# A change to a kernel

A Trainium2 kernel in raw Bass. Each change is traced through the code before it is run; then its result is given, and at the end why.

## The inputs

From the reference program:

~~~python
D_MODEL = 1024
BATCH = 1
SEQ = 256
DEPTH = 2
MEM_LEN = 256
BRANCH_W = D_MODEL
NH_M = 4
DV_M = BRANCH_W // NH_M
DQK_M = DV_M // 2
MLSTM_CHUNK = 64
CONV_K = 4
SGU_GROUPS = 4
SGU_CHUNK = 128
D_SGU = BRANCH_W
NH_X = 4
DH_X = BRANCH_W // NH_X
N_BRANCH = 3
DFF = 256 * ((8 * D_MODEL // 3 + 255) // 256)
N_NORMS = 7
EPS = 1e-6
NEG_INIT = -1e30
W_IN_SIZES = (2 * NH_M * DQK_M, NH_M * DV_M, NH_M * DV_M, NH_M, NH_M, D_SGU, D_SGU, NH_X * DH_X, N_BRANCH * BRANCH_W)
W_IN_COLS = sum(W_IN_SIZES)
GRID_W = 64
CTX_LEN = 256
NORM_EPS = 1e-6
FFN_DIM = 4 * D_MODEL
HEAD_DIM = 64
RWKV_DIM = D_MODEL // 2
RWKV_HEADS = RWKV_DIM // HEAD_DIM
DECAY_LORA = 64
AAA_LORA = 64
GATE_LORA = 128
RWKV_COLS = 3 * RWKV_DIM + DECAY_LORA + AAA_LORA + GATE_LORA
RWKV_GN_EPS = 64e-5
DIFF_V = 2 * HEAD_DIM
DIFF_HEADS = (D_MODEL // 2) // DIFF_V
DIFF_QK = DIFF_HEADS * 2 * HEAD_DIM
DIFF_COLS = 2 * DIFF_QK + DIFF_HEADS * DIFF_V
HYB_IN = RWKV_COLS + DIFF_COLS
Q_BLOCK = 128
def setup_inputs(seed=0):
    out = dict(first_inputs(seed))
    for name, value in second_inputs(seed + 1).items():
        if name != "x":
            out[name + "_2"] = value
    return out
def setup_inputs(seed=0):
    import zlib
    import numpy as np
    out = dict(_drawn_inputs(seed))
    spreads = {}
    factors = {'b_i': 8.0, 'norm_f_g_2': 3.006}
    for name, (base, spread) in spreads.items():
        noise = np.random.default_rng([zlib.crc32(name.encode()), seed]).standard_normal(out[name].shape)
        drawn = base * np.exp(spread * noise) if base else spread * noise
        out[name] = jnp.asarray(drawn.astype(out[name].dtype))
    for name, factor in factors.items():
        out[name] = (out[name] * factor).astype(out[name].dtype)
    return out
~~~

## The kernel

This version passes the check below. Parts that the changes do not touch are left out, as marked.

~~~python
import itertools
import math
from contextlib import ExitStack
import concourse.bass as bass
import numpy as np
from concourse import mybir
F32 = mybir.dt.float32
F32R = mybir.dt.float32r
ALU = mybir.AluOpType
ACT = mybir.ActivationFunctionType
AX = mybir.AxisListType.X
P = 128
D = 1024
# ... lines 14 to 29 left out
class Core:
# ... lines 31 to 36 left out
        self.lo_made = ctx.enter_context(nc.semaphore("weights_lo_made"))
# ... lines 38 to 41 left out
        self.multiplied = ctx.enter_context(nc.semaphore("units_multiplied"))
# ... lines 43 to 56 left out
        self.ps = ctx.enter_context(nc.psum_tensor("banks", [P, 8, BANK], F32))
# ... lines 58 to 66 left out
        self.taken_apart = ctx.enter_context(nc.semaphore("modulations_taken"))
# ... lines 68 to 165 left out
    def hi_unit(self, s, u, chunk, unit, x=None):
# ... lines 167 to 169 left out
        if x is not None:
            last = s.activation(self.stage_hi(u, x), x, ACT.Copy)
        last.then_inc(self.hi_made, 1)
    def lo_unit(self, v, u, unit, x=None):
# ... lines 174 to 176 left out
        if x is not None:
# ... lines 178 to 183 left out
    def split_unit(self, source, shape, x=None):
# ... lines 185 to 191 left out
        def _(s):
# ... lines 193 to 196 left out
            if x is not None:
# ... lines 198 to 200 left out
        def _(v):
            v.wait_ge(self.hi_made, n + 1)
            last = v.tensor_tensor(lo, raw, hi.bitcast(F32), ALU.subtract)
            if x is not None:
# ... lines 205 to 216 left out
    def gemm(self, count, source, shape, product, take_scalar, take_vector, after_scalar=False,
# ... lines 218 to 222 left out
        def empty_by_scalar(s, chunk, half):
            s.wait_ge(self.multiplied, chunk * UNITS + (m0 + 2 + UNITS))
            last = take_scalar(chunk, (half + h0) % 2, s)
            if last is None:
# ... lines 227 to 229 left out
        def empty_by_vector(v, chunk, half):
# ... lines 231 to 234 left out
            if last is None:
# ... lines 236 to 616 left out
def narrow(c):
    return c.x_t_split[:, :, SEQ:2 * SEQ], c.x_t_split[:, :, 0:SEQ]
def wide(c, tokens):
    return c.work_split[:, :, 0:tokens], c.x_t_split[:, :, 0:tokens]
def rows_stage(split):
    return split[:, 0:4, :].rearrange("p (s h) t -> p s h t", s=2)
def make_constants(c):
    c.ident = c.sb("identity", [P, P])
    c.ones = c.sb("ones", [P, P])
    c.upto = c.sb("mask_row_upto_column", [P, P])
    c.onward = c.sb("mask_row_from_column_on", [P, P])
    c.after = c.sb("mask_row_after_column", [P, NT, SEQ])
    c.future = c.sb("minus_big_where_key_after_query", [P, NT, SEQ])
    @c.block.gpsimd
    def _(g):
        g.wait_ge(c.steps_done, c.steps)
        g.memset(c.ident[:, :], 0.0).then_inc(c.steps_done, 1)
    c.steps += 1
    @c.block.gpsimd
    def _(g):
        g.wait_ge(c.steps_done, c.steps)
        g.affine_select(out=c.ident[:, :], in_=c.ident[:, :], compare_op=ALU.not_equal, fill=1.0, base=0,
                        pattern=[[-1, P]], channel_multiplier=1).then_inc(c.steps_done, 1)
    c.steps += 1
    @c.block.tensor
    def _(pe):
        pe.wait_ge(c.steps_done, c.steps)
    @c.block.gpsimd
    def _(g):
        g.memset(c.ones[:, :], 1.0)
        g.memset(c.upto[:, :], 1.0)
        g.memset(c.onward[:, :], 1.0)
        g.memset(c.after[:, :, :], 1.0)
        g.memset(c.future[:, :, :], 0.0).then_inc(c.steps_done, 1)
    c.steps += 1
    @c.block.gpsimd
    def _(g):
        g.wait_ge(c.steps_done, c.steps)
        g.affine_select(out=c.upto[:, :], in_=c.upto[:, :], compare_op=ALU.is_ge, fill=0.0, base=0,
                        pattern=[[1, P]], channel_multiplier=-1)
        g.affine_select(out=c.onward[:, :], in_=c.onward[:, :], compare_op=ALU.is_ge, fill=0.0, base=0,
                        pattern=[[-1, P]], channel_multiplier=1)
        g.affine_select(out=c.after[:, :, :], in_=c.after[:, :, :], compare_op=ALU.is_gt, fill=0.0, base=0,
                        pattern=[[P, NT], [-1, SEQ]], channel_multiplier=1)
        g.affine_select(out=c.future[:, :, :], in_=c.future[:, :, :], compare_op=ALU.is_ge, fill=-1e30,
                        base=0, pattern=[[P, NT], [-1, SEQ]], channel_multiplier=1).then_inc(c.steps_done, 1)
    c.steps += 1
def copy_halves(c, dst):
    def scalar(i, half, s):
        last = None
        for n in dst.scalar:
            last = s.activation(dst.place(i, n), dst.bank(half * 4 + n), ACT.Copy)
        return last
    def vector(i, half, v):
        last = None
        for n in dst.vector:
            last = v.tensor_copy(dst.place(i, n), dst.bank(half * 4 + n))
        return last
    return scalar, vector
class Copies:
    def __init__(self, c, place, banks, width=BANK):
        self.place = place
        self.scalar = [n for n in range(banks) if n % 2 == 0]
        self.vector = [n for n in range(banks) if n % 2 == 1]
        self.bank = lambda b: c.ps[:, b, 0:width]
def token_copies(c, dst, tiles, width=BANK):
    return copy_halves(c, Copies(c, lambda i, n: dst[:, tiles[n], bass.ds(i * width, width)], len(tiles), width))
class Stretch:
    def __init__(self, units, product, take_scalar=None, take_vector=None, ready=None, whole=False, pieces=None,
                 after_scalar=False, apart=False):
        self.units, self.product, self.ready, self.whole = units, product, ready, whole
        self.take_scalar, self.take_vector, self.after_scalar = take_scalar, take_vector, after_scalar
        self.pieces = pieces or [None] * len(units)
        self.multiplied = self.taken = None
        self.emitted, self.apart, self.numbers, self.banks = False, apart, {}, None
class Stream:
    def __init__(self, c, stretches, apart=()):
        self.c = c
        others = [(s, u) for s in apart for u in range(len(s.units))]
        self.todo = []
# ... lines 697 to 704 stand in the diff
        while self.split < min(n, len(self.todo)):
            stretch, u = self.todo[self.split]
            self.c.split_unit(*stretch.units[u], stretch.pieces[u])
            self.split += 1
    def run(self):
        c, due, due_apart = self.c, None, None
        first = c.units_split - self.split
        for i, (stretch, u) in enumerate(self.todo):
# ... lines 713 to 718 stand in the diff
                @c.block.tensor
                def _(pe):
                    if part == 0:
                        pe.wait_ge(c.lo_made, n + 1 + UNITS)
                    shape = stretch.units[u][1]
                    last = stretch.product(c.nc.tensor, stretch.banks, u, part, c.unit(c.hi_buf(n), shape),
                                           c.unit(c.lo_buf(n), shape))
                    if part == 1:
                        last.then_inc(c.multiplied, 1)
                if part == 0:
                    yield
            if due is not None and u == 1 and not stretch.apart:
                self.take(due)
                due = None
            if due_apart is not None:
                self.take_apart(due_apart)
                due_apart = None
            if u == len(stretch.units) - 1:
                stretch.multiplied = n + 1 + 2
                if stretch.apart:
                    due_apart = stretch
                elif not stretch.whole:
                    due = stretch
            yield
        if due is not None:
            self.take(due)
        if due_apart is not None:
            self.take_apart(due_apart)
    def begin(self, stretch):
        c = self.c
        if stretch.ready:
            stretch.ready()
        if stretch.apart:
            n = c.apart_taken
            @c.block.tensor
            def _(pe):
                pe.wait_ge(c.taken_apart, n)
            return
        free = c.taken if stretch.whole else c.taken - 1
        if stretch.whole:
            stretch.banks = 0
        else:
            stretch.banks, c.half = 2 * c.half, 1 - c.half
            stretch.taken = c.taken + 1
            c.taken += 1
        @c.block.tensor
        def _(pe):
            pe.wait_ge(c.taken_by_scalar, free)
            pe.wait_ge(c.taken_by_vector, free)
    def take_apart(self, stretch):
        c = self.c
        stretch.emitted = True
        @c.block.scalar
        def _(s):
            s.wait_ge(c.multiplied, stretch.multiplied)
            stretch.take_scalar(s).then_inc(c.taken_apart, 1)
        c.apart_taken += 1
        stretch.taken = c.apart_taken
    def take(self, stretch):
        c = self.c
        stretch.emitted = True
        @c.block.scalar
        def _(s):
            s.wait_ge(c.multiplied, stretch.multiplied)
            last = stretch.take_scalar(s, stretch.banks) if stretch.take_scalar else None
            if last is None:
                s.sem_inc(c.taken_by_scalar, 1)
            else:
                last.then_inc(c.taken_by_scalar, 1)
        @c.block.vector
        def _(v):
            v.wait_ge(c.multiplied, stretch.multiplied)
            if stretch.after_scalar:
                v.wait_ge(c.taken_by_scalar, stretch.taken)
            last = stretch.take_vector(v, stretch.banks) if stretch.take_vector else None
            if last is None:
                v.sem_inc(c.taken_by_vector, 1)
            else:
                last.then_inc(c.taken_by_vector, 1)
class Slot:
# ... lines 799 to 849 left out
def rows_stretch(c, hidden, k_chunks, w_rows):
    w_v = w_rows.rearrange("(k p) n -> p k n", p=P)
    full = k_chunks // UNITS * UNITS
    units = [(w_v[:, k:k + 1, :], (1, D)) for k in range(full)]
    units += [(w_v[:, k:k + 1, half * BANK:(half + 1) * BANK], (1, BANK)) for k in range(full, k_chunks)
# ... lines 855 to 864 left out
    stretch = Stretch(units, product, whole=True, pieces=[hidden[:, k:k + 1, :] for k in ks])
# ... lines 866 to 1060 left out
def mlstm(c, qk_t, v_tok, og, gates, lf, out, temps, stretches):
# ... lines 1062 to 1084 left out
    def bank(first, h, cut=SEQ):
# ... lines 1086 to 1111 left out
    for t in range(NT):
# ... lines 1113 to 1170 left out
        def _(pe):
            taken(pe, c, stretches["v"])
# ... lines 1173 to 1386 left out
def first_block(c, a):
# ... lines 1388 to 1415 left out
    def modulations(first):
        def chunk(n):
# ... lines 1418 to 1425 left out
            return Stretch(token_units(a["ada_w_2"][layer], at), product, scalar, apart=True)
        return [chunk(n) for n in range(first, first + 6)]
    def modulation_columns(first, stretches):
        ch = c.side
        for n in range(first, first + 6):
            stretch = stretches[n - first]
# ... lines 1432 to 1515 left out
    def run(stream, side=None):
        for _ in stream.run():
            if side is not None:
# ... lines 1519 to 1737 left out
    for layer in range(DEPTH):
# ... lines 1739 to 1741 left out
        for _ in memory:
# ... lines 1743 to 1746 left out
        stretches = mixing_stretches(layer, st, sides)
        stream = Stream(c, stretches)
# ... lines 1749 to 1757 left out
        sides.append(side)
        run(stream, side)
        for _ in side:
# ... lines 1761 to 1782 left out
        for _ in stream.columns:
# ... lines 1784 to 2111 left out
        def bank(self, n, width=BANK, parts=P):
# ... lines 2113 to 2798 left out
        banks = 4 // per_bank
# ... lines 2800 to 2869 left out
    before = cols_of(c.future)[:, 2 * P:3 * P]
# ... lines 2871 to 3182 left out
        banks = 4 * tokens // BANK
# ... lines 3184 to 3264 left out
~~~

## The check

Each version is built for the chip and then run in the instruction-level simulator with its race detector on. The run must end, and the outputs must be finite and agree with the reference within bounds. A version can fail by a data race, a semaphore race, a deadlock, NaN or inf, wrong values, a read of memory that it has not written, or a refusal by the build. The simulator fills memory that was never written with NaN and refuses most reads of bytes that still belong to an earlier tile.

## Change 1, to the kernel above

~~~diff
--- before.py
+++ after.py
@@ -697,8 +697,10 @@
         for s in stretches:
             for u in range(len(s.units)):
                 self.todo.append((s, u))
-                if others and len(self.todo) % 3 == 2:
-                    self.todo.append(others.pop(0))
+                boundary = u == len(s.units) - 1 and len(stretches) > 1 and s is stretches[-2]
+                for _ in range(4 if boundary else len(self.todo) % 4 == 2):
+                    if others:
+                        self.todo.append(others.pop(0))
         assert not others
         self.split = 0
     def split_ahead(self, n):
@@ -713,6 +715,9 @@
             self.split_ahead(i + 2)
             n = first + i
             stretch.numbers[u] = n
+            if due_apart is not None and stretch.apart:
+                self.take_apart(due_apart)
+                due_apart = None
             if u == 0:
                 self.begin(stretch)
             for part in range(2):
~~~

### Trace

1. The hunks.
   - In `Stream.__init__`, the test `len(self.todo) % 3 == 2` becomes a loop. It pops four apart units after the last unit of `stretches[-2]`, and elsewhere one when the length modulo 4 is 2. This touches the order of `todo`, and through it the unit numbers `n`, `hi_buf(n)` and `lo_buf(n)`.
   - In `run`, before `self.begin(stretch)`, a pending `due_apart` is taken if the next unit is apart. This touches the scalar queue, `taken_apart`, `c.apart_taken` and the apart PSUM bank.

2. Pop loop, first trips. After two normal units the length is 2 and one apart unit goes in (length 3). Normals then give 4, 5, 6, and 6 % 4 == 2 pops the next (7); then 8, 9, 10 pops again. The rate is one apart unit per three normals, where it was one per two. `range(True)` is `range(1)`, so the boolean operand is legal Python. Popping with `pop(0)` keeps the order of apart units.

3. Does `assert not others` still hold? The lists given to the stream with `apart` are left out, as is `token_units`. As a plausible size, take a DFF of 2816 with gate and up in 11 stretches of 4 units (44), then a row stretch of about 24 units, and six modulation chunks of 4 units (24 apart). At normal 44 the length is 58 with 14 popped; the boundary makes 18 and length 62. The last stretch then gives 63, 64, 65, 66, popping at its fourth unit and every third after. Six more fit within 24 units. The real counts are not printed, so this is a risk that the printed lines do not settle; they show no failure.

4. Can adjacent apart units now cross a stretch end? Yes: in the sized example the four boundary units are apart numbers 14 to 17, which are units 2 and 3 of one chunk and 0 and 1 of the next. In the old order a normal unit always followed an apart one, and `take_apart(due_apart)` ran after it. Without the second hunk, `begin` would read `n = c.apart_taken` too early and the new matmuls could overwrite a bank the scalar engine still reads.

5. The second hunk against that. Let the last unit of the old chunk be i-1, so `due_apart` is set with `multiplied = (n - 1) + 1 + 2`. At i, `take_apart` emits the scalar wait and read with `.then_inc(c.taken_apart, 1)`, and `c.apart_taken += 1` follows. Only then does `begin` capture `n = c.apart_taken`, so `pe.wait_ge(c.taken_apart, n)` includes that read. The increment sits on the reading instruction, which the Trainium skill's PSUM page requires for a completion signal. The bank reuse is closed.

6. Does that wait make a cycle? At i, `split_ahead(i + 2)` has put the split of i+1 on the scalar queue before the take. With even two split buffers that split needs unit i-1 multiplied, and PE finishes i-1 before stopping at i. The take itself needs only i-1. No cycle follows. `due_apart` is set to None, so the later block does not take it twice.

7. What of `due` over four apart units? `due` waits for `u == 1 and not stretch.apart`, so the last half stays pending across the boundary. Apart units use no half: `begin` returns before touching `c.half` or `c.taken`. Then whole u 0 waits `free = c.taken`, which needs the pending take, emitted after whole u 1. The scalar queue meets the split of j+2 before it when u 0 and u 1 are neighbours, as in the old order with 44 normals (lengths 67, 68).

8. Could an apart unit fall between whole u 0 and u 1 now? That needs the length after u 0 to be 2 modulo 4. In the sized example it is 63, remainder 3, so the pair stays adjacent and no extra split stands before the take. The number of split buffers is in lines left out.

9. Other readers of order. Non-whole stretches wait `c.taken - 1`, which leaves out the pending take, so inserted units do not bind there. Hidden pieces for the row stretch are split no earlier relative to the takes than before. `stretch.numbers[u] = n` is set per unit. A final `due_apart` is taken after the loop, so each apart stretch's `emitted` flag is set.

10. Weighing: the riskiest new access is the first matmul of an apart chunk directly behind another chunk, closed by taking `due_apart` before `begin` reads `c.apart_taken`. Remaining risks are the assert and the position of whole u 1, both resting on unseen counts. The forecast is a pass.

Verdict before the run: it passes the check (chance of passing: 76 in 100).

### Result

The version passed the check. It also gave the right result on a Trainium2 chip.

## Why change 1 passed

A near version failed with a data race:

~~~text
PsumBankConflict: PSUM bank conflict (core 0): PE WRITE(banks) and the earlier Activation READ(banks) both use PSUM bank 6, partitions 0-31, and nothing orders them: the earlier instruction is Activation instruction #93 and engine PE is only synchronized with Activation instructions through #91.
Prior Instruction I-2832 : ACT Activation wait:S[units_multiplied]>=62 out=[dt.float32@arena_set+13848:[[40576, 4], [1, 512]]] in=[dt.float32@banks_set+3072:[[4096, 4], [1, 512]], 0, 1, 0] func=ActivationFunctionType.Copy  update:S[modulations_taken]++1
[cut]
~~~

From that version to this one:

~~~diff
--- before.py
+++ after.py
@@ -716,4 +716,7 @@
             n = first + i
             stretch.numbers[u] = n
+            if due_apart is not None and stretch.apart:
+                self.take_apart(due_apart)
+                due_apart = None
             if u == 0:
                 self.begin(stretch)
~~~

The riskiest place is two apart units standing together in `todo`. The loop `for _ in range(4 if boundary else len(self.todo) % 4 == 2)` can pop the last unit of one modulation stretch and the first unit of the next in one run. `begin` makes PE wait only for `n = c.apart_taken`, a count fixed when the code is emitted.

The added `if due_apart is not None and stretch.apart:` takes the pending stretch first. `take_apart` emits the scalar read with `.then_inc(c.taken_apart, 1)` and raises `c.apart_taken`, so the `n` that `begin` reads next covers that read.

The near version lacks these lines, so the take is emitted only after the new unit's products. Its message names Activation #93, an `ActivationFunctionType.Copy` from bank 6 that updates `modulations_taken`, while PE is synchronized only through #91. The PE write is likely the next chunk's first product; the printed part of the message gives it no id.

The rule comes from the message and from the Trainium skill's PSUM page: TensorE writing and ScalarE reading one bank and quadrant must be ordered. The unchanged `take_apart` after each unit sufficed before, because the old order put at most one apart unit between normal ones.

The trace in hindsight. The forecast was right. Step 5 decided it: the take before `begin` puts the pending read into `n`. Step 4 names exactly the overwrite that the near version's run shows.

One sentence of step 9 is false at the guessed sizes: "Hidden pieces for the row stretch are split no earlier relative to the takes than before." In the old order an apart unit stood between whole u 1 and u 2, so the split of u 2 was emitted after the last pending take. Now u 2 directly follows u 1, and `split_ahead(i + 2)` emits its split before that take. This does no harm where the piece of u 2 is written by an earlier stretch, and the pass agrees with that. 

Steps 3, 4, 7 and 8 used guessed stretch sizes. With 44 normal units the recount gives the same numbers: 14 popped, length 58, then 18 and 62, and old lengths 67 and 68. If the stream's first number is 0, apart number 15 is unit 59, and 59 + 1 + 2 = 62, the value in the message's wait. That agrees with the guess but does not prove it.

The pass settles the open `assert not others` and the doubt over split buffers for this build; the buffer count stays unprinted.

To carry over. When units of a stream are reordered so that two stretches sharing a PSUM bank can become adjacent, check that the first one's read is counted in the semaphore target before the second one's wait value is captured.
